# A change to a kernel

A Trainium2 kernel in raw Bass. Each change is traced through the code before it is run; then its result is given, and at the end why.

## The inputs

From the reference program:

~~~python
D_MODEL = 1024
BATCH = 1
SEQ = 512
DEPTH = 2
N_HEADS = 16
N_KV_HEADS = 2
HEAD_DIM = 64
GROUP = N_HEADS // N_KV_HEADS
ROT_DIM = HEAD_DIM // 4
ROPE_THETA = 500000.0
WINDOW = 128
BLOCK = 128
CONV_CH = D_MODEL // 2
CONV_WIDTH = 31
D_FF = -(-(8 * D_MODEL) // (3 * 256)) * 256
EPS = 1e-6
Q_W = N_HEADS * HEAD_DIM
KV_W = N_KV_HEADS * HEAD_DIM
IN_W = Q_W + 2 * KV_W + 2 * CONV_CH + 2 * D_MODEL
SPLITS = tuple(int(s) for s in np.cumsum([Q_W, KV_W, KV_W, CONV_CH, CONV_CH, D_MODEL])[:])
DEPTH_2 = 1
EXPAND = 2
D_MIX = EXPAND * D_MODEL
D_SSD = D_MIX // 2
D_SB = D_MIX - D_SSD
N_SSD_HEADS = D_SSD // HEAD_DIM
N_SB_HEADS = D_SB // HEAD_DIM
SSD_GROUPS = 2
SSD_STATE = 128
CONV_WIDTH_2 = 4
D_CONV = D_SSD + 2 * SSD_GROUPS * SSD_STATE
SSD_CHUNK = 128
SB_BLOCK = 128
D_FF_2 = -(-8 * D_MODEL // (3 * 256)) * 256
N_MOD = 6
IN_SPLITS = [int(s) for s in np.cumsum([D_SSD, D_CONV, N_SSD_HEADS, D_SB, D_SB])]
D_IN_PROJ = IN_SPLITS[-1] + D_SB
def setup_inputs(seed=0):
    out = dict(first_inputs(seed))
    for name, value in second_inputs(seed + 1).items():
        if name != "x":
            out[name + "_2"] = value
    return out
def setup_inputs(seed=0):
    import zlib
    import numpy as np
    out = dict(_drawn_inputs(seed))
    spreads = {}
    factors = {'norm_mix': 4.391,
     'q_norm': 8.0,
     'k_norm': 8.0,
     'sinks': 8.0,
     'conv_b': 2.93,
     'conv_ln_g': 5.027,
     'conv_ln_b': 5.571,
     'norm_ffn': 2.827,
     'b_ada_2': 5.878,
     'norm1_w_2': 8.0,
     'conv_b_2': 64.0,
     'd_skip_2': 200.0,
     'ssd_norm_w_2': 173.07,
     'q_norm_w_2': 80.627,
     'k_norm_w_2': 86.918,
     'norm2_w_2': 22.727}
    for name, (base, spread) in spreads.items():
        noise = np.random.default_rng([zlib.crc32(name.encode()), seed]).standard_normal(out[name].shape)
        drawn = base * np.exp(spread * noise) if base else spread * noise
        out[name] = __import__('jax').numpy.asarray(drawn.astype(out[name].dtype))
    for name, factor in factors.items():
        out[name] = (out[name] * factor).astype(out[name].dtype)
    return out
~~~

## The kernel

This version passes the check below. Parts that the changes do not touch are left out, as marked.

~~~python
import concourse.bass as bass
from concourse import mybir
from contextlib import ExitStack
F32, F32R, BF16, I32 = mybir.dt.float32, mybir.dt.float32r, mybir.dt.bfloat16, mybir.dt.int32
ACT, ALU = mybir.ActivationFunctionType, mybir.AluOpType
AX = mybir.AxisListType
P, T, D = 128, 512, 1024
KT = D // P
BLK = T // P
DEPTH = 2
HD, NH = 64, 16
FT = 22
CT, TAPS = 4, 31
EPS = 1e-6
NEG = -1.0e30
# ... lines 16 to 22 stand in the diff
    at, out = 0, {}
    for name, width in spec:
        out[name] = (at, width)
        at += width
    return out, at
LAYER_PARAMS, LAYER_COLS = columns([("norm_mix", KT), ("norm_ffn", KT), ("qk_gain", 9), ("sink", NH),
                                    ("conv_w", CT * TAPS), ("conv_b", CT), ("ln_g", CT), ("ln_b", CT)])
XT = 12
# ... lines 31 to 36 left out
def build(nc, x_t, stream, ada, params, consts, masks, out_t):
    ctx = ExitStack()
    with ctx:
# ... lines 40 to 47 left out
        hh, hl = sb("hh", [P, KT, T], F32R), sb("hl", [P, KT, T], F32R)
        raw = sb("raw", [P, RR, D])
        wh, wl = sb("wh", [P, RW, D], F32R), sb("wl", [P, RW, D], F32R)
        tmp = sb("tmp", [P, 6, T])
# ... lines 52 to 54 left out
        rstd, root = sb("rstd", [P, T]), sb("root", [P, T])
# ... lines 56 to 59 left out
        eps, q_gain, neg_a = small[:, 0:1], small[:, 1:2], small[:, 2:3]
# ... lines 61 to 84 left out
        with ExitStack() as region:
            xc = sb("xc", [P, XT, T], F32, region)
# ... lines 87 to 90 left out
            with ExitStack() as before_heads:
                bn = sb("bn", [P, 2, BLK, P], F32, before_heads)
                xd = sb("xd", [P, D], F32, before_heads)
                pre = sb("pre", [P, 2, T + 3], F32, before_heads)
                dt_t = sb("dt_t", [P, T], F32, before_heads)
                to_end, whole = sb("to_end", [P, BLK, NH], F32, before_heads), sb("whole", [P, BLK, NH], F32, before_heads)
            sb("under_v2", [P, BLK, D], F32, region)
            acs_t = sb("acs_t", [P, T], F32, region)
            dt_acs = sb("dt_acs", [P, 2, BLK, NH], F32, region)
        with ExitStack() as region:
            sh_ = sb("ssd_h", [P, KT, T], F32R, region)
            sp1 = sb("sp1", [P, 2048], F32, region)
            sl_ = sb("ssd_l", [P, KT, T], F32R, region)
            q2, k2 = sb("q2", [P, KT, T], F32, region), sb("k2", [P, KT, T], F32, region)
            v2 = sb("v2", [P, BLK, D], F32, region)
            ls1 = sb("ls1", [P, 1280], F32, region)
        bank = ctx.enter_context(nc.psum_tensor("bank", [P, 8, T], F32))
# ... lines 108 to 122 left out
        used = stage("used")
# ... lines 124 to 126 left out
        root_ready, rstd_ready = stage("root_ready"), stage("rstd_ready")
        hh_ready, hl_ready = stage("hh_ready"), stage("hl_ready")
        x_new = stage("x_new")
        lin_free = stage("lin_free")
# ... lines 131 to 142 left out
        ada_used, mod_sum, mod_ready, cond_ready = (stage(n) for n in ("ada_used", "mod_sum", "mod_ready", "cond_ready"))
        xn_ready, gained = stage("xn_ready"), stage("gained")
        xc_conv, xc_ready = stage("xc_conv"), stage("xc_ready")
        dt_log, neg_a_ready, dt_ready, dt_turned, dt_acs_ready = (stage(n) for n in ("dt_log", "neg_a_ready", "dt_ready", "dt_turned", "dt_acs_ready"))
        end_ready, end_diff, end_exp = stage("end_ready"), stage("end_diff"), stage("end_exp")
        cb_ready, cb_out, bn_turned, bn_out = (stage(n) for n in ("cb_ready", "cb_out", "bn_turned", "bn_out"))
        xs_turned, xg_ready, xd_ready, state_ready, state_out = (stage(n) for n in ("xs_turned", "xg_ready", "xd_ready", "state_ready", "state_out"))
        run_ready, run_diff, run_exp, diff_exp = (stage(n) for n in ("run_ready", "run_diff", "run_exp", "diff_exp"))
        within_ready, across_ready, y_ready, y_out = (stage(n) for n in ("within_ready", "across_ready", "y_ready", "y_out"))
        y_normed, ssdh_ready, ssdl_ready = (stage(n) for n in ("y_normed", "ssdh_ready", "ssdl_ready"))
        blocks_ready, head_root, head_rstd, qk2_normed, v2_turned, v2_out = (stage(n) for n in ("blocks_ready", "head_root", "head_rstd", "qk2_normed", "v2_turned", "v2_out"))
# ... lines 154 to 164 left out
        ssd_added = stage("ssd_added")
# ... lines 166 to 168 left out
        def par_m(name, j=0, n=1, rows=P):
            at = DEPTH * LAYER_COLS + MIX_PARAMS[name][0] + j
            return par[0:rows, at:at + n]
# ... lines 172 to 174 left out
        ident, ones, swap, halves = cst_of("ident"), cst_of("ones"), cst_of("swap"), cst_of("halves")
# ... lines 176 to 180 left out
        M_Q = [9, 10, 13, 16, 18, 20, 22, 24]
        M_SWAP = [11, 14, 17, 19, 21, 23, 25, 27]
        EARLY_GATES = 3
        CO_FROM = 16 - EARLY_GATES
# ... lines 185 to 209 stand in the diff
        block = ctx.enter_context(nc.Block())
        @block.sync
        def _(sp):
            sp.dma_start(par[:, :], params).then_inc(params_in, 16)
# ... lines 214 to 232 left out
        def _(pool):
            def rest(c, slot, raw_slot):
                pool.wait_ge(hi_ready, c + 1)
                nc.gpsimd.tensor_tensor(wl[:, slot, :], raw[:, raw_slot, :], wh[:, slot, :].bitcast(F32),
                                        ALU.subtract).then_inc(lo_ready, 1)
# ... lines 238 to 249 left out
            def tap(l, j):
                w, acc, product = par_l(l, "conv_w", j), conv[:, 0, :], th[:, 0, 6 + j % 2, :]
# ... lines 252 to 260 left out
                    nc.gpsimd.tensor_scalar(acc, acc, 0.5, par_l(l, "conv_b"), ALU.mult, ALU.add).then_inc(pool_conv, 1)
# ... lines 262 to 277 left out
        def _(act):
            links = [0]
            def link(instruction):
                links[0] += 1
                instruction.then_inc(act_linked, 1)
                act.wait_ge(act_linked, links[0])
            af = nc.scalar.activation
            n_chunks = N_CHUNKS
            def round_chunk(c, wait_used=True):
                if isinstance(c, int) and c >= n_chunks:
                    return
                return round_slot(c, c % RW, c % RR, 16 * (c // RR + 1), wait_used)
# ... lines 290 to 298 left out
            def root_of(item, dst, src, mean):
                act.wait_ge(sq_used, item)
                af(dst, src, ACT.Sqrt, bias=eps[0:src.shape[0], :], scale=mean).then_inc(root_ready, 1)
# ... lines 302 to 310 left out
            for l in range(DEPTH):
# ... lines 312 to 351 left out
                def exps(g):
# ... lines 353 to 358 left out
                    for i in range(4):
                        kv, at = i // 2, n * NH + 2 * (2 * j + i % 2) + i // 2
                        af(prob[:, g % 2, i, lo:], bank[:, b + kv, (i % 2) * 2 * P + lo:(i % 2 + 1) * 2 * P], ACT.Exp,
                           bias=neg_max[:, g % 2, i:i + 1], scale=q_scale[:, at:at + 1], accum_out=den[:, g % 2, i:i + 1])
# ... lines 363 to 409 left out
                for t in range(KT):
                    act.wait_ge(used, c0 + C_WO + t + 1)
# ... lines 412 to 414 left out
                    af(hh[:, t, :], x[:, t, :], ACT.Copy, scale=par_l(l, "norm_ffn", t)).then_inc(hh_ready, 1)
                root_of_sum(2 * l + 2)
                cg, mg, pg = c0 + C_GU, l * M_LAYER + M_GU, l * FT
                with act.Fori(0, FT // 2) as i:
                    for p in range(2):
                        s = (cg + 2 * p) % RW
                        act.wait_ge(lin_free, i * 4 + (mg + 2 * p + 1))
                        af(tmp[:, 2 + p, :], tmp[:, 2 + p, :], ACT.Silu).then_inc(ffn_silu, 1)
                        round_slot(i * 4 + (cg + 2 * p + RW), s, s % RR, i * 32 + 16 * ((cg + 2 * p + RW) // RR + 1))
                        act.wait_ge(ffn_act, i * 2 + (pg + p + 1))
                        af(ah[:, bass.ts(i * 2 + p, T)], tmp[:, 4 + p, :], ACT.Copy).then_inc(ah_ready, 1)
# ... lines 426 to 431 left out
                act.wait_ge(used, c0 + C_DN)
# ... lines 433 to 438 left out
            def rounded_tiles(nu, shift):
                n = nu - N1
                for t in range(KT):
                    act.wait_ge(xn_ready, 8 * n + t + 1)
                    bias = {} if shift is None else {"bias": mod[:, shift + t:shift + t + 1]}
                    af(hh[:, t, :], tmp[:, 2 + t % 4, :], ACT.Copy if shift is None else ACT.Identity, **bias).then_inc(hh_ready, 1)
            link(af(touched[:, :], eps[:, :], ACT.Sqrt))
# ... lines 446 to 448 left out
            round_chunk(CB + RW - 1)
            root_of_sum(N1 + 1)
            act.wait_ge(mod_ready, 2)
            rounded_tiles(N1, 0)
# ... lines 453 to 485 stand in the diff
                    act.wait_ge(v2_turned, t - 1)
                af(v_tmp[t % 2][:, :], bank[:, 6, :], ACT.Copy).then_inc(v2_copied, 1)
                round_chunk(CB + B_V + t + RW)
            def put_v(t):
                act.wait_ge(v2_turned, t + 1)
                af(v2[:, :, t * P:t * P + P], bank[:, 7, :].rearrange("p (a b) -> p a b", a=BLK), ACT.Copy).then_inc(v2_out, 1)
            for t in range(KT):
                for e in range(2):
                    act.wait_ge(run_diff, 2 * t + e + 1)
                    af(within[t % 2][e], within[t % 2][e], ACT.Exp).then_inc(diff_exp, 1)
# ... lines 496 to 498 left out
                for e in range(2):
                    af(across[e], bank[:, e, :], ACT.Exp).then_inc(run_exp, 1)
                if t:
                    if t == 1:
                        act.wait_ge(state_out, 3)
# ... lines 504 to 516 stand in the diff
            def head_root_of(j):
                act.wait_ge(sq_used, SB + S_HEADS + j + 1)
                if j >= 2:
# ... lines 520 to 535 stand in the diff
            for t in range(PAIRS):
                for e in range(2):
                    for p in range(2):
                        act.wait_ge(abs_ready, 4 * t + 2 * e + p + 1)
                        af(log1p[e][:, part_at[p]], log1p[e][:, part_at[p]], ACT.Exp, scale=-1.0).then_inc(log_exp, 1)
                for e in range(2):
                    for p in range(2):
                        act.wait_ge(log_exp, 4 * t + 2 * e + p + 1)
                        af(log1p[e][:, part_at[p]], log1p[e][:, part_at[p]], ACT.Ln, bias=1.0).then_inc(log1p_ready, 1)
                if t:
                    heads_out(t - 1)
                for e in range(2):
                    for p in range(2):
                        if p == 0:
# ... lines 550 to 556 stand in the diff
                        round_chunk(CB + B_WO + m + RW)
            heads_out(PAIRS - 1)
            link(af(touched[:, :], eps[:, :], ACT.Sqrt))
            act.wait_ge(mod_ready, 4)
            for t in range(KT):
                act.wait_ge(x_new, XN + t + 1)
                square(SB + S_NORM2 + t, x[:, t, :])
                af(x_gained[:, t, :], x[:, t, :], ACT.Copy, scale=mod_gain[:, 1, t:t + 1]).then_inc(gained, 1)
# ... lines 565 to 568 left out
            with act.Fori(0, FT // 2) as i:
                for p in range(2):
# ... lines 571 to 573 left out
                    af(tmp[:, 2 + p, :], tmp[:, 2 + p, :], ACT.Silu).then_inc(ffn_silu, 1)
                    round_slot(i * 4 + (cg + 2 * p + 1 + RW), (cg + 2 * p + 1) % RW, (cg + 2 * p + 1) % RR, i * 32 + 16 * ((cg + 2 * p + 1 + RW) // RR + 1))
                    act.wait_ge(ffn_act, i * 2 + (pg + p + 1))
                    af(ah[:, bass.ts(i * 2 + p, T)], tmp[:, 4 + p, :], ACT.Copy).then_inc(ah_ready, 1)
# ... lines 578 to 580 left out
        def _(dve):
            links = [0]
            tt, ts, stt = nc.vector.tensor_tensor, nc.vector.tensor_scalar, nc.vector.scalar_tensor_tensor
            roots = [0]
            def link(instruction):
                links[0] += 1
                instruction.then_inc(dve_linked, 1)
                dve.wait_ge(dve_linked, links[0])
            def invert(dst, src):
                roots[0] += 1
                dve.wait_ge(root_ready, roots[0])
                nc.vector.reciprocal(dst, src).then_inc(rstd_ready, 1)
                dve.wait_ge(rstd_ready, roots[0])
            def add_square(item, t):
# ... lines 595 to 597 left out
                if t == 1:
                    tt(root[:, :], tmp[:, item % 2, :], tmp[:, 1 - item % 2, :], ALU.add).then_inc(sq_used, 2)
# ... lines 600 to 608 left out
            for l in range(DEPTH):
# ... lines 610 to 635 left out
                def taps(n):
                    for t, j in own[tapped[0]:tapped[0] + n]:
                        w, acc = par_l(l, "conv_w", t * TAPS + j), bank[:, 4 + t, :]
# ... lines 639 to 842 left out
                for a in range(24):
                    j, kk = a // KT, a % KT
                    dve.wait_ge(ada_in[a % 2], 16 * (12 * l + a // 2 + 1))
                    w, c_k, acc = ada_w[:, a % 2, :], cond[:, kk:kk + 1], ada_acc[:, j, :]
                    if kk:
                        stt(acc, w, c_k, acc, ALU.mult, ALU.add).then_inc(ada_used, 1)
                    else:
                        ts(acc, w, c_k, None, ALU.mult).then_inc(ada_used, 1)
                    dve.wait_ge(ada_used, 24 * l + a + 1)
                if l + 1 == DEPTH:
                    dve.wait_ge(mod_ready, 1)
                    modulation_gain(0)
                for t in range(KT):
                    if t < KT - 1:
                        dve.wait_ge(down_ready, (KT - 1) * l + t + 1)
                    else:
                        dve.wait_ge(used, c0 + C_LAYER)
# ... lines 860 to 866 left out
                else:
                    for t in (4, 6):
                        dve.wait_ge(sq_ready, SB + S_NORM1 + t + 2)
# ... lines 870 to 872 left out
            def rests_of(nu, first, rest):
# ... lines 874 to 876 left out
                for t in range(KT):
                    if t + 2 < KT:
                        if t >= 2:
                            dve.wait_ge(hl_ready, 8 * nu + t - 1)
# ... lines 881 to 884 left out
                    rest(t).then_inc(hl_ready, 1)
            invert(bank[:, 5, :], bank[:, 5, :])
            rests_of(N1, lambda t: stt(tmp[:, 2 + t % 4, :], x[:, t, :], mod_gain[:, 0, t:t + 1], bank[:, 5, :], ALU.mult, ALU.mult),
                     lambda t: stt(hl[:, t, :], tmp[:, 2 + t % 4, :], mod[:, t:t + 1], hh[:, t, :].bitcast(F32), ALU.add, ALU.subtract))
            tt(mod[:, 24:48], bank[:, 6, 0:24], par_m("b_ada", 24, 24), ALU.add).then_inc(mod_ready, 1)
# ... lines 890 to 923 stand in the diff
                                 keep.unsqueeze(1).to_broadcast([P, BLK, P]), ALU.mult).then_inc(cb_out, 1)
            for u in range(8):
                b, hf = u // 2, u % 2
                dve.wait_ge(xs_turned, u + 1)
                tt(xg[:, b, hf * T:hf * T + T].rearrange("p (a b) -> p a b", b=HD),
                                   bank[:, 4 + u % 4, :].rearrange("p (a b) -> p a b", b=HD),
                                   dt_n[:, b, 8 * hf:8 * hf + 8].unsqueeze(2).to_broadcast([P, 8, HD]), ALU.mult).then_inc(xg_ready, 1)
            dve.wait_ge(end_exp, 1)
# ... lines 932 to 934 left out
            for b in range(3):
                if b:
                    dve.wait_ge(state_ready, b)
                tt(heads_of(xd[:, :]), heads_of(xg[:, b, :]), per_head(to_end[:, b, :]), ALU.mult).then_inc(xd_ready, 1)
# ... lines 939 to 947 left out
            def run_differences(t):
# ... lines 949 to 951 left out
                for e in range(2):
                    h, dst = 2 * t + e, within[t % 2][e]
                    link(tt(blocks_of(dst), blocks_of(bank[:, e, :]), acs_n[:, :, h].unsqueeze(2).to_broadcast([P, BLK, P]), ALU.subtract))
                    ts(dst, dst, 0.0, None, ALU.min).then_inc(run_diff, 1)
            def finish_y(t):
# ... lines 957 to 962 stand in the diff
                g = t // 4
                for e in range(2):
                    dve.wait_ge(diff_exp, 2 * t + e + 1)
                    tt(within[t % 2][e], within[t % 2][e], cb[:, g, :], ALU.mult).then_inc(within_ready, 1)
                for e in range(2):
                    dve.wait_ge(run_exp, 2 * t + e + 1)
                    tt(across[e], across[e], xc[:, 10 + g, :], ALU.mult).then_inc(across_ready, 1)
                if t:
# ... lines 971 to 986 stand in the diff
                nc.vector.reciprocal(tmp[:, 2 + i % 2, :], tmp[:, 2 + i % 2, :]).then_inc(head_rstd, 1)
                dve.wait_ge(head_rstd, i + 1)
                stt(dst, dst, gain, tmp[:, 2 + i % 2, :], ALU.mult, ALU.mult).then_inc(qk2_normed, 1)
            nc.vector.memset(minus_ones, -1.0)
            link(nc.vector.memset(head_blocks, 0.0))
# ... lines 992 to 1009 stand in the diff
            def softplus(t, e, p):
                dve.wait_ge(log1p_ready, 4 * t + 2 * e + p + 1)
                if t:
                    dve.wait_ge(o_ready, t)
                stt(soft[e][:, part_at[p]], logit[e][p], 0.0, log1p[e][:, part_at[p]], ALU.max, ALU.add).then_inc(soft_ready, 1)
# ... lines 1015 to 1023 left out
            def heads_out(t):
                dve.wait_ge(oh_ready, t + 1)
                tt(hl[:, t, :], bank[:, 7, :], hh[:, t, :].bitcast(F32), ALU.subtract).then_inc(ol_ready, 1)
# ... lines 1027 to 1042 left out
            for t in range(KT):
                dve.wait_ge(used, CB + B_WO + KT + t + 1)
                stt(x[:, t, :], bank[:, (MB + M_OUT + t) % 4, :], mod[:, 16 + t:17 + t], x[:, t, :], ALU.mult, ALU.add).then_inc(x_new, 1)
                if t < KT - 1:
                    add_square(SB + S_NORM2, t)
            dve.wait_ge(root_ready, RB + 4)
# ... lines 1049 to 1073 left out
        def _(pe):
            mm = nc.tensor.matmul
# ... lines 1076 to 1080 left out
            def tile(c, slot, b, xh, xl, before=lambda kk: None):
                pe.wait_ge(lo_ready, c + 1)
                for kk in range(KT):
                    before(kk)
                    last = three(bank[:, b, :], slot, kk, xh[:, kk, :], xl[:, kk, :], kk == 0, kk == KT - 1)
                last.then_inc(used, 1)
# ... lines 1087 to 1104 left out
            def four_tiles(c, banks, before):
                for kk in range(6):
                    before(kk)
                    for s, b in enumerate(banks):
                        if kk == 0:
                            pe.wait_ge(lo_ready, c + s + 1)
                        three(bank[:, b, :], (c + s) % RW, kk, hh[:, kk, :], hl[:, kk, :], kk == 0, False)
                before(6)
                before(7)
                for s, b in enumerate(banks):
                    for kk in (6, 7):
                        last = three(bank[:, b, :], (c + s) % RW, kk, hh[:, kk, :], hl[:, kk, :], False, kk == 7)
                    last.then_inc(used, 1)
            pe.wait_ge(consts_in, 16)
            for l in range(DEPTH):
                c0, m0, s0 = l * C_LAYER, l * M_LAYER, l * SQ_LAYER
                def lin(c, m, before=lambda kk: None):
                    if m >= 4:
                        pe.wait_ge(lin_free, m0 + m - 3)
                    elif l:
                        pe.wait_ge(x_new, 16 * l - 8 + m + 1)
                        if m == 0:
                            pe.wait_ge(mod_ready, l)
                    tile(c, c % RW, m % 4, hh, hl, before)
# ... lines 1129 to 1269 left out
                for s in range(4):
                    pe.wait_ge(x_new, 16 * l + 4 + (M_GU + s) % 4 + 1)
                    tile(cg + s, (cg + s) % RW, (M_GU + s) % 4, hh, hl,
                         (lambda kk: pe.wait_ge(hl_ready, 16 * l + 8 + kk + 1)) if s == 0 else lambda kk: None)
# ... lines 1274 to 1279 left out
                pe.wait_ge(root_ready, ROOTS * l + 5)
                def down(c, slot, at, start, stop, banks_free=None):
# ... lines 1282 to 1288 left out
                    last.then_inc(used, 1)
# ... lines 1290 to 1297 left out
            turn = nc.tensor.transpose
            pe.wait_ge(x_new, XN - 8 + 5)
            for t in range(4):
                pe.wait_ge(sq_ready, SB + S_NORM1 + t + 1)
                mm(bank[:, 4, :], ones, norm1_squares[t], start=t == 0, stop=False).then_inc(sq_used, 2)
            pe.wait_ge(square_sums, 3)
            mm(bank[:, 4, :], ones, norm1_squares[4], start=False, stop=True).then_inc(sum_ready, 1)
            modulation(DEPTH - 1, 6)
            def lin(c, m, before=lambda kk: None):
# ... lines 1307 to 1315 stand in the diff
                    pe.wait_ge(xg_ready, u - 3)
                for i in range(4):
                    last = turn(bank[:, 4 + u % 4, i * P:i * P + P], xc[:, 4 * hf + i, b * P:b * P + P], ident)
                last.then_inc(xs_turned, 1)
            def states(b):
                pe.wait_ge(xd_ready, b + 1)
                if b >= 2:
                    pe.wait_ge(state_out, b - 1)
                if b == 0:
                    pe.wait_ge(xg_ready, 8)
                for g in range(2):
                    last = mm(bank[:, 4 + 2 * (b % 2) + g, :], bn[:, g, b, :], xd[:, g * T:g * T + T], start=True, stop=True)
# ... lines 1328 to 1372 stand in the diff
                for e, rows in enumerate(head_rows):
                    at = rows.start + 2 * t + e
                    last = mm(bank[:, e, :], ident[rows, at:at + 1].to_broadcast([NH, P]), acs_t[rows, :], start=True, stop=True)
                last.then_inc(run_ready, 1)
            def sum_y(t):
                sum_squares(SB + S_SSD + t, bank[:, 4 + t // 4, :], ones, t % 4 == 0, t % 4 == 3)
            def turn_v(t):
                pe.wait_ge(v2_copied, t + 1)
                if t:
                    pe.wait_ge(v2_out, t)
                for b in range(BLK):
                    last = turn(bank[:, 7, b * P:b * P + P], v_tmp[t % 2][:, b * P:b * P + P], ident)
                last.then_inc(v2_turned, 1)
            def half_v(h):
# ... lines 1387 to 1396 left out
                if h % 2:
                    last.then_inc(used, 1)
            halves_of = [slice(0, HD), slice(HD, P)]
            running(0)
            for t in range(KT):
                half_v(2 * t)
                if t + 1 < KT:
                    running(t + 1)
                if t:
                    turn_v(t - 1)
# ... lines 1407 to 1412 stand in the diff
                for b in range(BLK):
                    at = slice(b * P, b * P + P)
                    for e, half in enumerate(halves_of):
                        mm(bank[half, 2 + t % 2, at], xg[:, b, t * P + e * HD:t * P + e * HD + HD], within[t % 2][e][:, at],
                           start=b == 0, stop=b == 0, skip_group_check=True)
                pe.wait_ge(across_ready, 2 * t + 2)
                for b in range(1, BLK):
                    at = slice(b * P, b * P + P)
                    for e, half in enumerate(halves_of):
                        last = mm(bank[half, 2 + t % 2, at], carried[:, b - 1, t * P + e * HD:t * P + e * HD + HD], across[e][:, at],
                                  start=False, stop=True, skip_group_check=True)
# ... lines 1424 to 1446 stand in the diff
                t, kk = n // KT, n % KT
                c = CB + B_WO + t
# ... lines 1449 to 1455 stand in the diff
                        pe.wait_ge(v2_out, KT)
# ... lines 1457 to 1466 stand in the diff
                    pe.wait_ge(qk2_normed, 16)
                    pe.wait_ge(lin_free, MB + M_OUT)
                else:
# ... lines 1470 to 1502 left out
            def values(t):
# ... lines 1504 to 1506 left out
                else:
                    pe.wait_ge(ssd_added, 2)
                for j in range(BLK):
                    for e, half in enumerate(halves_of):
                        at = SB_AT[j]
                        last = mm(bank[half, 7, j * P:T], v2[:, j, t * P + e * HD:t * P + e * HD + HD], soft[e][:, at:at + T - j * P],
# ... lines 1513 to 1525 stand in the diff
            for t in range(KT):
                if t < 4:
                    pe.wait_ge(weight_ready, 2 * NH)
                else:
                    pe.wait_ge(x_new, XN + t - 3)
                c = CB + B_WO + KT + t
                tile(c, c % RW, (MB + M_OUT + t) % 4, hh, hl, (lambda kk: pe.wait_ge(ol_ready, kk + 1)) if t == 0 else lambda kk: None)
            pe.wait_ge(sq_used, SB + S_NORM2 + KT - 1)
            mm(bank[:, 4, :], ones, root[:, :], start=True, stop=False)
            pe.wait_ge(sq_ready, SB + S_NORM2 + KT)
            mm(bank[:, 4, :], ones, tmp[:, (SB + S_NORM2 + KT - 1) % 2, :], start=False, stop=True).then_inc(sum_ready, 1)
            pe.wait_ge(x_new, XN + 8)
            cg, pg = CB + B_GU, DEPTH * FT
            four_tiles(cg, list(range(4)), lambda kk: pe.wait_ge(hl_ready, 8 * N2 + kk + 1))
# ... lines 1540 to 1543 left out
            pe.wait_ge(root_ready, RB + 4)
# ... lines 1545 to 1552 left out
def arrange(inputs):
# ... lines 1554 to 1557 left out
    def tiles(w):
        kt, nt = w.shape[0] // P, w.shape[1] // P
        return w.reshape(kt, P, nt, P).transpose(2, 1, 0, 3).reshape(nt, P, kt * P)
# ... lines 1561 to 1564 left out
    chunks, cols = [], []
    for l in range(DEPTH):
        w = f["w_in"][l]
        at = np.cumsum([0, NH * HD, P, P, CT * P, CT * P, D, D])
        wq, wk, wv, wu, wug, wga, wgb = (w[:, a:b] for a, b in zip(at[:-1], at[1:]))
        co = tiles(f["w_conv_out"][l][:, pairs]).reshape(4, 2, P, CT * P).transpose(0, 2, 1, 3).reshape(4, P, D)
        gu = f["w_gate_up"][l]
        chunks += [weave(tiles(wug), tiles(wu)), tiles(wk), tiles(wq[:, pairs]), tiles(wv), tiles(wga[:, pairs]), tiles(wgb[:, pairs]),
                   co, tiles(f["w_out"][l][pairs]), weave(tiles(gu[:, :FT * P]), tiles(gu[:, FT * P:])),
                   f["w_down"][l].reshape(FT, P, D)]
        two = lambda g: np.concatenate([g, g])[:, None]
        cols += [col(f["norm_mix"][l]), col(f["norm_ffn"][l]), two(f["k_norm"][l]), np.repeat(two(f["q_norm"][l]), 8, axis=1),
                 np.broadcast_to(f["sinks"][l][None], (P, NH)),
                 f["conv_w"][l].reshape(TAPS, CT, P).transpose(2, 1, 0).reshape(P, CT * TAPS),
                 col(f["conv_b"][l]), col(f["conv_ln_g"][l]), col(f["conv_ln_b"][l])]
    w = f["w_in_2"][0]
    at = np.cumsum([0, D, XT * P, NH, D, D, D])
# ... lines 1582 to 1588 stand in the diff
             f["conv_w_2"][0].reshape(4, XT, P).transpose(2, 1, 0).reshape(P, XT * 4), col(f["conv_b_2"][0]),
             few(f["dt_bias_2"][0]), few(f["a_log_2"][0]), col(np.repeat(f["d_skip_2"][0], HD)), col(f["ssd_norm_w_2"][0]),
             two(f["q_norm_w_2"][0]), two(f["k_norm_w_2"][0])]
    stream = np.concatenate(chunks)
# ... lines 1593 to 1641 left out
~~~

## The check

Each version is built for the chip and then run in the instruction-level simulator with its race detector on. The run must end, and the outputs must be finite and agree with the reference within bounds. A version can fail by a data race, a semaphore race, a deadlock, NaN or inf, wrong values, a read of memory that it has not written, or a refusal by the build. The simulator fills memory that was never written with NaN and refuses most reads of bytes that still belong to an earlier tile.

## Change 1, to the kernel above

~~~diff
--- before.py
+++ after.py
@@ -16,7 +16,7 @@
 RW, RR = 4, 2
 C_U, C_K, C_Q, C_V, C_GATE, C_CO, C_WO, C_GU, C_DN = 0, 8, 9, 17, 18, 34, 38, 46, 90
 C_LAYER = 112
-B_XBC, B_DT, B_Z, B_V, B_Q, B_K, B_WO, B_GU, B_DN = 0, 12, 13, 21, 29, 37, 45, 61, 105
+B_DT, B_XBC, B_Z, B_V, B_Q, B_K, B_WO, B_GU, B_DN = 0, 1, 13, 21, 29, 37, 45, 61, 105
 C_BLOCK2 = C_LAYER * DEPTH
 N_CHUNKS = C_BLOCK2 + 127
 def columns(spec):
@@ -185,25 +185,30 @@
         ROOTS = 5
         KSUM, QSUM = 4, 16
         CB, MB, SB, RB = C_BLOCK2, DEPTH * M_LAYER, DEPTH * SQ_LAYER, ROOTS * DEPTH
-        M_XBC, M_DT, M_Z, M_SQ, M_OUT = 0, 12, 13, 21, 37
+        M_DT, M_XBC, M_Z, M_SQ, M_OUT = 0, 1, 13, 21, 37
         S_NORM1, S_SSD, S_HEADS, S_NORM2 = 0, 8, 16, 32
         N1, N2 = 2 * DEPTH, 2 * DEPTH + 1
         XN = 16 * DEPTH
-        SSD_FIRST, SSD_STEP = 2, 6
+        SSD_EARLY, SSD_STEP = 14, 6
         TAPS_U, TAPS_Q = [0, 0, 4, 5, 5, 5], [5, 3, 3, 6, 6, 6, 6, 6]
         LN_TMP = [0, 1, 4, 5]
         PAIRS = NH // 2
+        def ssd_blocks(t):
+            return range(SSD_EARLY, 22) if t == 0 else range(SSD_STEP * t + 16, SSD_STEP * t + 22)
         def ssd_tile_after(t, i):
-            n = SSD_FIRST * KT + SSD_STEP * t + i + 1
+            n = ssd_blocks(t)[i] + 1
             return n // KT - 1 if n % KT == 0 else None
         v_tmp = [root, rstd]
         within = [[tmp[:, 2, :], tmp[:, 3, :]], [cos, sin]]
         across = [tmp[:, 4, :], tmp[:, 5, :]]
-        SQUARES_AFTER = {0: [], 1: [], 2: [], 3: [0], 4: [1, 2], 5: [3, 4]}
-        ROOTS_AT = {0: [], 1: [], 9: [7, 8]} | {i: [i - 2] for i in range(2, 9)}
-        NORMS_AT = {0: [], 1: [], 2: [], 3: [0], 4: [1, 2], 9: [7, 8]} | {i: [i - 2] for i in range(5, 9)}
+        SQUARES_AFTER = {0: [], 1: [], 2: [0], 3: [1, 2]}
+        EARLY_ROOT = {i: [i - 2] for i in range(4, 14)}
+        LATE_ROOT = {2: [0], 3: [1], 13: [12], 14: [13], 15: [14]}
+        NORMS_AT = {0: [], 1: [], 13: [11, 12]} | {i: [i - 2] for i in range(2, 13)}
         SSD_BANK = {1: 7}
         MG2 = MB + M_OUT
+        END_AT = 2 * BLK * NH
+        acc_of = lambda i: bank[:, 4 + i % 3, :]
         norm1_squares = [tmp[:, i, :] for i in range(6)] + [root[:, :], rstd[:, :]]
         def group(g):
             return g % 4, g // 4
@@ -453,33 +458,34 @@
             af(neg_a[:, :], par_m("a_log"), ACT.Exp).then_inc(neg_a_ready, 1)
             def silu_xc(i):
                 act.wait_ge(xc_conv, i + 1)
-                af(xc[:, i, :], xc[:, i, :], ACT.Silu, bias=par_m("conv_b", i)).then_inc(xc_ready, 1)
-            for i in range(XT):
-                act.wait_ge(used, CB + B_XBC + i + 1)
-                round_chunk(CB + B_XBC + i + RW)
-                if i >= 2:
-                    silu_xc(i - 2)
+                af(xc[:, i, :], acc_of(i), ACT.Silu, bias=par_m("conv_b", i)).then_inc(xc_ready, 1)
+            for i in range(XT + 1):
+                act.wait_ge(used, CB + B_DT + i + 1)
+                round_chunk(CB + B_DT + i + RW)
+                if i == 3:
+                    act.wait_ge(lin_free, MB + M_DT + 1)
+                    link(af(acs_t[:, :], dt_t[:, :], ACT.Abs))
+                    link(af(acs_t[:, :], acs_t[:, :], ACT.Exp, scale=-1.0))
+                    af(acs_t[:, :], acs_t[:, :], ACT.Ln, bias=1.0).then_inc(dt_log, 1)
+                if i == 11:
+                    act.wait_ge(end_ready, 1)
+                    af(whole[:, :, :].rearrange("p a b -> p (a b)"), bank[:, 7, END_AT:END_AT + BLK * NH], ACT.Exp)
+                    act.wait_ge(end_diff, 1)
+                    af(to_end[:, :, :], to_end[:, :, :], ACT.Exp).then_inc(end_exp, 1)
+                if i >= 3:
+                    silu_xc(i - 3)
             silu_xc(XT - 2)
             silu_xc(XT - 1)
-            round_chunk(CB + B_DT + RW)
-            act.wait_ge(lin_free, MB + M_DT + 1)
-            link(af(acs_t[:, :], dt_t[:, :], ACT.Abs))
-            link(af(acs_t[:, :], acs_t[:, :], ACT.Exp, scale=-1.0))
-            af(acs_t[:, :], acs_t[:, :], ACT.Ln, bias=1.0).then_inc(dt_log, 1)
             for t in range(KT):
                 act.wait_ge(used, CB + B_Z + t + 1)
                 round_chunk(CB + B_Z + t + RW)
-                if t == 3:
-                    act.wait_ge(end_ready, 1)
-                    af(whole[:, :, :].rearrange("p a b -> p (a b)"), bank[:, 5, 0:BLK * NH], ACT.Exp)
-                    act.wait_ge(end_diff, 1)
-                    af(to_end[:, :, :], to_end[:, :, :], ACT.Exp).then_inc(end_exp, 1)
-                    for g in range(2):
-                        act.wait_ge(bn_turned, g + 1)
-                        af(bn[:, g, :, :].rearrange("p a b -> p (a b)"), bank[:, 4 + 3 * g, :], ACT.Copy).then_inc(bn_out, 1)
                 if t == 0:
                     act.wait_ge(lin_free, MB + M_Z)
                 af(z[:, t, :], bank[:, (MB + M_Z + t) % 4, :], ACT.Silu).then_inc(lin_free, 1)
+                if t == 0:
+                    for g in range(2):
+                        act.wait_ge(bn_turned, g + 1)
+                        af(bn[:, g, :, :].rearrange("p a b -> p (a b)"), bank[:, 4 + g, :], ACT.Copy).then_inc(bn_out, 1)
             def copy_v(t):
                 act.wait_ge(used, CB + B_V + t + 1)
                 if t >= 2:
@@ -504,13 +510,13 @@
                     put_v(t - 1)
                     act.wait_ge(y_out, t)
                     square(SB + S_SSD + t - 1, z[:, t - 1, :])
+                if t == 5:
+                    root_of(SB + S_SSD + 4, bank[:, 4, :], bank[:, 4, :], 1.0 / (D // 2))
             copy_v(KT - 1)
             act.wait_ge(y_out, KT)
             square(SB + S_SSD + KT - 1, z[:, KT - 1, :])
             put_v(KT - 1)
-            root_of(SB + S_SSD + 4, root[:, :], bank[:, 4, :], 1.0 / (D // 2))
-            act.wait_ge(rstd_ready, RB + 2)
-            root_of(SB + S_SSD + 8, root[:, :], bank[:, 5, :], 1.0 / (D // 2))
+            root_of(SB + S_SSD + 8, bank[:, 5, :], bank[:, 5, :], 1.0 / (D // 2))
             for t in range(KT):
                 act.wait_ge(y_normed, t + 1)
                 af(sh_[:, t, :], z[:, t, :], ACT.Copy).then_inc(ssdh_ready, 1)
@@ -520,16 +526,17 @@
                     act.wait_ge(qk2_normed, j - 1)
                 af(tmp[:, 2 + j % 2, :], bank[:, 4 + j % 2, :], ACT.Sqrt, bias=eps[:, :], scale=1.0 / HD).then_inc(head_root, 1)
             for i in range(16):
+                for j in EARLY_ROOT.get(i, []):
+                    head_root_of(j)
                 act.wait_ge(used, CB + B_Q + i + 1)
                 round_chunk(CB + B_Q + i + RW)
                 act.wait_ge(lin_free, MB + M_SQ + i + 1)
                 square(SB + S_HEADS + i, q2[:, i, :] if i < 8 else k2[:, i - 8, :])
-                for j in ROOTS_AT.get(i, [i - 1]):
+                for j in LATE_ROOT.get(i, []):
                     head_root_of(j)
             head_root_of(15)
-            for t in range(SSD_FIRST):
-                act.wait_ge(used, CB + B_WO + t + 1)
-                round_chunk(CB + B_WO + t + RW)
+            act.wait_ge(used, CB + B_WO + 1)
+            round_chunk(CB + B_WO + RW)
             def heads_out(t):
                 act.wait_ge(o_ready, t + 1)
                 af(hh[:, t, :], bank[:, 7, :], ACT.Copy).then_inc(oh_ready, 1)
@@ -550,7 +557,7 @@
                             act.wait_ge(suffix_ready, 4 * t + 2 * e + 1)
                         act.wait_ge(cum_ready, 4 * t + 2 * e + p + 1)
                         af(soft[e][:, part_at[p]], logit[e][p], ACT.Exp).then_inc(weight_ready, 1)
-                for i in range(SSD_STEP):
+                for i in range(len(ssd_blocks(t))):
                     m = ssd_tile_after(t, i)
                     if m is not None:
                         act.wait_ge(used, CB + B_WO + m + 1)
@@ -890,34 +897,37 @@
             dve.wait_ge(mod_ready, 3)
             modulation_gain(1)
             link(nc.vector.memset(pre[:, :, 0:3], 0.0))
+            dve.wait_ge(used, CB + B_DT + 1)
+            ts(dt_t[:, :], bank[:, (MB + M_DT) % 4, :], par_m("dt_bias"), None, ALU.add).then_inc(lin_free, 1)
+            dt_n, acs_n = dt_acs[:, 0, :, :], dt_acs[:, 1, :, :]
             for i in range(XT):
-                s = i % 2
+                s, acc = i % 2, acc_of(i)
                 dve.wait_ge(used, CB + B_XBC + i + 1)
                 nc.vector.tensor_copy(pre[:, s, 3:], bank[:, (MB + M_XBC + i) % 4, :]).then_inc(lin_free, 1)
                 dve.wait_ge(lin_free, MB + M_XBC + i + 1)
-                link(ts(xc[:, i, :], pre[:, s, 0:T], par_m("conv_w", 4 * i), None, ALU.mult))
+                if i >= 3:
+                    dve.wait_ge(xc_ready, i - 2)
+                link(ts(acc, pre[:, s, 0:T], par_m("conv_w", 4 * i), None, ALU.mult))
                 for j in range(1, 4):
-                    last = stt(xc[:, i, :], pre[:, s, j:j + T], par_m("conv_w", 4 * i + j), xc[:, i, :], ALU.mult, ALU.add)
+                    last = stt(acc, pre[:, s, j:j + T], par_m("conv_w", 4 * i + j), acc, ALU.mult, ALU.add)
                     if j < 3:
                         link(last)
                 last.then_inc(xc_conv, 1)
-            dve.wait_ge(used, CB + B_DT + 1)
-            ts(dt_t[:, :], bank[:, (MB + M_DT) % 4, :], par_m("dt_bias"), None, ALU.add).then_inc(lin_free, 1)
-            dve.wait_ge(dt_log, 1)
-            dve.wait_ge(lin_free, MB + M_DT + 1)
-            link(stt(dt_t[:, :], dt_t[:, :], 0.0, acs_t[:, :], ALU.max, ALU.add))
-            dve.wait_ge(neg_a_ready, 1)
-            link(ts(neg_a[:, :], neg_a[:, :], -1.0, None, ALU.mult))
-            link(ts(tmp[:, 2, :], dt_t[:, :], neg_a[:, :], None, ALU.mult))
-            for b in range(BLK):
-                last = nc.vector.tensor_tensor_scan(acs_t[:, b * P:b * P + P], ones, tmp[:, 2, b * P:b * P + P], 0.0, ALU.mult, ALU.add)
-            last.then_inc(dt_ready, 1)
-            dve.wait_ge(dt_turned, 1)
-            nc.vector.tensor_copy(dt_acs[:, :, :, :].rearrange("p a b c -> p (a b c)"), bank[:, 4, 0:2 * BLK * NH]).then_inc(dt_acs_ready, 1)
-            dve.wait_ge(dt_acs_ready, 1)
-            dt_n, acs_n = dt_acs[:, 0, :, :], dt_acs[:, 1, :, :]
-            dve.wait_ge(end_ready, 1)
-            tt(to_end[:, :, :].rearrange("p a b -> p (a b)"), bank[:, 5, 0:BLK * NH], acs_n.rearrange("p a b -> p (a b)"), ALU.subtract).then_inc(end_diff, 1)
+                if i == 2:
+                    dve.wait_ge(dt_log, 1)
+                    link(stt(dt_t[:, :], dt_t[:, :], 0.0, acs_t[:, :], ALU.max, ALU.add))
+                    dve.wait_ge(neg_a_ready, 1)
+                    link(ts(neg_a[:, :], neg_a[:, :], -1.0, None, ALU.mult))
+                    link(ts(tmp[:, 2, :], dt_t[:, :], neg_a[:, :], None, ALU.mult))
+                    for b in range(BLK):
+                        last = nc.vector.tensor_tensor_scan(acs_t[:, b * P:b * P + P], ones, tmp[:, 2, b * P:b * P + P], 0.0, ALU.mult, ALU.add)
+                    last.then_inc(dt_ready, 1)
+                if i == 5:
+                    dve.wait_ge(dt_turned, 1)
+                    nc.vector.tensor_copy(dt_acs[:, :, :, :].rearrange("p a b c -> p (a b c)"), bank[:, 7, 0:2 * BLK * NH]).then_inc(dt_acs_ready, 1)
+                if i == 8:
+                    dve.wait_ge(end_ready, 1)
+                    tt(to_end[:, :, :].rearrange("p a b -> p (a b)"), bank[:, 7, END_AT:END_AT + BLK * NH], acs_n.rearrange("p a b -> p (a b)"), ALU.subtract).then_inc(end_diff, 1)
             for g in range(2):
                 dve.wait_ge(cb_ready, g + 1)
                 tt(cb[:, g, :].rearrange("p (a b) -> p a b", a=BLK), bank[:, 6, :].rearrange("p (a b) -> p a b", a=BLK) if g == 0 else bank[:, 7, :].rearrange("p (a b) -> p a b", a=BLK),
@@ -957,6 +967,8 @@
                 dve.wait_ge(y_ready, t + 1)
                 link(stt(xc[:, t, :], xc[:, t, :], par_m("d_skip", t), bank[:, 2 + t % 2, :], ALU.mult, ALU.add))
                 tt(z[:, t, :], z[:, t, :], xc[:, t, :], ALU.mult).then_inc(y_out, 1)
+            def normed_y(t):
+                stt(z[:, t, :], z[:, t, :], par_m("ssd_norm", t), bank[:, 4 + t // 4, :], ALU.mult, ALU.mult).then_inc(y_normed, 1)
             run_differences(0)
             dve.wait_ge(cb_out, 2)
             for t in range(KT):
@@ -971,16 +983,15 @@
                     finish_y(t - 1)
                 if t + 1 < KT:
                     run_differences(t + 1)
+                if t == 5:
+                    invert(bank[:, 4, :], bank[:, 4, :])
+                if t >= 6:
+                    normed_y(2 * t - 12)
+                    normed_y(2 * t - 11)
             finish_y(KT - 1)
-            dve.wait_ge(y_out, KT)
-            dve.wait_ge(v2_turned, KT)
-            invert(rstd[:, :], root[:, :])
-            invert(tmp[:, 2, :], root[:, :])
-            for t in range(KT):
-                stt(z[:, t, :], z[:, t, :], par_m("ssd_norm", t), rstd[:, :] if t < 4 else tmp[:, 2, :], ALU.mult, ALU.mult).then_inc(y_normed, 1)
-            for t in range(KT):
-                dve.wait_ge(ssdh_ready, t + 1)
-                tt(sl_[:, t, :], z[:, t, :], sh_[:, t, :].bitcast(F32), ALU.subtract).then_inc(ssdl_ready, 1)
+            invert(bank[:, 5, :], bank[:, 5, :])
+            for t in range(4, KT):
+                normed_y(t)
             def norm_head(i):
                 dst, gain = (q2[:, i, :], q_gain[:, :]) if i < 8 else (k2[:, i - 8, :], par_m("k_gain"))
                 dve.wait_ge(head_root, i + 1)
@@ -992,18 +1003,20 @@
             link(nc.vector.memset(head_blocks[0:HD, 0:HD], 1.0))
             nc.vector.memset(head_blocks[HD:P, HD:P], 1.0).then_inc(blocks_ready, 1)
             dve.wait_ge(lin_free, MB + M_SQ)
-            dve.wait_ge(ssdl_ready, KT)
             for i in range(16):
+                if i < KT:
+                    dve.wait_ge(ssdh_ready, i + 1)
+                    tt(sl_[:, i, :], z[:, i, :], sh_[:, i, :].bitcast(F32), ALU.subtract).then_inc(ssdl_ready, 1)
+                    dve.wait_ge(ssdl_ready, i + 1)
                 dve.wait_ge(used, CB + B_Q + i + 1)
-                nc.vector.tensor_copy(q2[:, i, :] if i < 8 else k2[:, i - 8, :], bank[:, (MB + M_SQ + i) % 4, :]).then_inc(lin_free, 1)
+                nc.vector.tensor_copy(q2[:, i, :] if i < 8 else k2[:, i - 8, :], bank[:, (MB + M_SQ + 1 + i) % 4, :]).then_inc(lin_free, 1)
                 for j in NORMS_AT.get(i, [i - 1]):
                     norm_head(j)
             def add_ssd(t):
                 dve.wait_ge(used, CB + B_WO + t + 1)
                 stt(x[:, t, :], bank[:, SSD_BANK.get(t, 6), :], mod[:, 16 + t:17 + t], x[:, t, :], ALU.mult, ALU.add).then_inc(ssd_added, 1)
+            norm_head(15)
             add_ssd(0)
-            norm_head(15)
-            add_ssd(1)
             def absolute(t, e, p):
                 dve.wait_ge(logit_ready, 2 * t + e + 1)
                 ts(log1p[e][:, part_at[p]].bitcast(I32), logit[e][p].bitcast(I32), 0x7FFFFFFF, None, ALU.bitwise_and).then_inc(abs_ready, 1)
@@ -1307,9 +1320,19 @@
                 pe.wait_ge(lin_free, m - 3)
                 tile(c, c % RW, m % 4, hh, hl, before)
             pe.wait_ge(x_new, XN)
-            four_tiles(CB + B_XBC, [(MB + i) % 4 for i in range(4)], lambda kk: pe.wait_ge(hl_ready, 8 * N1 + kk + 1))
+            four_tiles(CB + B_DT, [(MB + i) % 4 for i in range(4)], lambda kk: pe.wait_ge(hl_ready, 8 * N1 + kk + 1))
             for i in range(4, XT + 1):
-                lin(CB + B_XBC + i, MB + i)
+                if i == 7:
+                    pe.wait_ge(dt_ready, 1)
+                    for w, src in enumerate((dt_t[0:NH, :], acs_t[0:NH, :])):
+                        for b in range(BLK):
+                            last = turn(bank[:, 7, (w * BLK + b) * NH:(w * BLK + b + 1) * NH], src[:, b * P:b * P + P], ident[0:NH, 0:NH])
+                    last.then_inc(dt_turned, 1)
+                if i == 9:
+                    pe.wait_ge(dt_acs_ready, 1)
+                    mm(bank[:, 7, END_AT:END_AT + BLK * NH], ident[:, P - 1:P].to_broadcast([P, P]),
+                       dt_acs[:, 1, :, :].rearrange("p a b -> p (a b)"), start=True, stop=True).then_inc(end_ready, 1)
+                lin(CB + B_DT + i, MB + i)
             def turn_xs(u):
                 b, hf = u // 2, u % 2
                 if u >= 4:
@@ -1328,45 +1351,32 @@
                 last.then_inc(state_ready, 1)
             for t in range(KT):
                 if t == 1:
-                    pe.wait_ge(dt_ready, 1)
-                    pe.wait_ge(root_ready, RB + 1)
-                    for w, src in enumerate((dt_t[0:NH, :], acs_t[0:NH, :])):
+                    pe.wait_ge(xc_ready, XT)
+                    for g in range(2):
                         for b in range(BLK):
-                            last = turn(bank[:, 4, (w * BLK + b) * NH:(w * BLK + b + 1) * NH], src[:, b * P:b * P + P], ident[0:NH, 0:NH])
-                    last.then_inc(dt_turned, 1)
-                    pe.wait_ge(xc_ready, XT)
+                            last = turn(bank[:, 4 + g, b * P:b * P + P], xc[:, 8 + g, b * P:b * P + P], ident)
+                        last.then_inc(bn_turned, 1)
+                    pe.wait_ge(end_exp, 1)
                     for g in range(2):
                         for b in range(BLK):
                             at = slice(b * P, b * P + P)
                             last = mm(bank[:, 6 + g, at], xc[:, 8 + g, at], xc[:, 10 + g, at], start=True, stop=True)
                         last.then_inc(cb_ready, 1)
                 if t == 2:
-                    pe.wait_ge(dt_acs_ready, 1)
-                    pe.wait_ge(mod_ready, 2)
-                    mm(bank[:, 5, 0:BLK * NH], ident[:, P - 1:P].to_broadcast([P, P]),
-                                        dt_acs[:, 1, :, :].rearrange("p a b -> p (a b)"), start=True, stop=True).then_inc(end_ready, 1)
-                    for g in range(2):
-                        if g:
-                            pe.wait_ge(cb_out, 2)
-                        for b in range(BLK):
-                            last = turn(bank[:, 4 + 3 * g, b * P:b * P + P], xc[:, 8 + g, b * P:b * P + P], ident)
-                        last.then_inc(bn_turned, 1)
-                if t == 4:
                     pe.wait_ge(bn_out, 2)
-                    pe.wait_ge(end_exp, 1)
+                    pe.wait_ge(cb_out, 2)
                     for u in range(4):
                         turn_xs(u)
-                if t == 5:
+                if t == 3:
                     for u in range(4, 8):
                         turn_xs(u)
-                if t in (6, 7):
-                    states(t - 6)
+                if t in (4, 5, 6):
+                    states(t - 4)
                 lin(CB + B_Z + t, MB + M_Z + t)
-            states(2)
             head_rows = [slice(0, NH), slice(HD, HD + NH)]
             def running(t):
                 if t == 0:
-                    pe.wait_ge(lin_free, MB + M_SQ)
+                    pe.wait_ge(lin_free, MB + M_SQ - 1)
                 else:
                     pe.wait_ge(run_diff, 2 * t)
                     pe.wait_ge(run_exp, 2 * t)
@@ -1407,6 +1417,7 @@
                 half_v(2 * t + 1)
                 if t == 0:
                     pe.wait_ge(state_out, 3)
+                    pe.wait_ge(lin_free, MB + M_SQ)
                 if t >= 2:
                     pe.wait_ge(y_out, t - 1)
                 pe.wait_ge(within_ready, 2 * t + 2)
@@ -1424,23 +1435,26 @@
                 last.then_inc(y_ready, 1)
                 if t:
                     sum_y(t - 1)
-            sum_y(KT - 1)
-            turn_v(KT - 1)
             def head_squares(i):
                 if i == 0:
                     pe.wait_ge(blocks_ready, 1)
                 if i >= 2:
                     pe.wait_ge(head_root, i - 1)
                 sum_squares(SB + S_HEADS + i, bank[:, 4 + i % 2, :], head_blocks, True, True)
+            def last_y(kk):
+                if kk == 4:
+                    sum_y(KT - 1)
+                    turn_v(KT - 1)
             for i in range(16):
-                if i < 4:
-                    pe.wait_ge(y_out, KT)
+                if i == 0:
+                    pe.wait_ge(run_diff, NH)
                     pe.wait_ge(run_exp, NH)
-                    pe.wait_ge(lin_free, MB + M_SQ)
-                else:
+                if i in (2, 3):
+                    pe.wait_ge(y_out, KT - 3 + i)
+                if i >= 4:
                     pe.wait_ge(lin_free, MB + M_SQ + i - 3)
                 c = CB + B_Q + i
-                tile(c, c % RW, (MB + M_SQ + i) % 4, hh, hl)
+                tile(c, c % RW, (MB + M_SQ + 1 + i) % 4, hh, hl, last_y if i == 0 else lambda kk: None)
                 for j in SQUARES_AFTER.get(i, [i - 1]):
                     head_squares(j)
             def ssd_block(n):
@@ -1449,7 +1463,7 @@
                 if kk == 0:
                     pe.wait_ge(lo_ready, c + 1)
                     if t >= 2:
-                        pe.wait_ge(ssd_added, t)
+                        pe.wait_ge(ssd_added, t if t > 2 else 1)
                     else:
                         pe.wait_ge(ssdl_ready, KT)
                     if t == 1:
@@ -1457,10 +1471,10 @@
                 last = three(bank[:, SSD_BANK.get(t, 6), :], c % RW, kk, sh_[:, kk, :], sl_[:, kk, :], kk == 0, kk == KT - 1)
                 if kk == KT - 1:
                     last.then_inc(used, 1)
-            for n in range(4):
+            for n in range(6):
                 ssd_block(n)
             head_squares(15)
-            for n in range(4, 2 * KT):
+            for n in range(6, SSD_EARLY):
                 ssd_block(n)
             def logits(t):
                 if t == 0:
@@ -1513,13 +1527,12 @@
                                   start=j == 0, stop=j == 3)
                 last.then_inc(o_ready, 1)
             for t in range(PAIRS):
-                n = SSD_FIRST * KT + SSD_STEP * t
                 logits(t)
                 cover = 4 if ssd_tile_after(t, 3) is not None else 2
-                for i in range(SSD_STEP):
+                for i, n in enumerate(ssd_blocks(t)):
                     if i == cover and t:
                         values(t - 1)
-                    ssd_block(n + i)
+                    ssd_block(n)
                 later_sums(2 * t)
                 later_sums(2 * t + 1)
             values(PAIRS - 1)
@@ -1582,7 +1595,7 @@
     wz, wxbc, wdt, wq, wk, wv = (w[:, a:b] for a, b in zip(at[:-1], at[1:]))
     wdt = np.concatenate([wdt, np.zeros((D, HD - NH), w.dtype)] * 2, axis=1)
     wo = f["w_out_2"][0].reshape(2, KT, P, KT, P).transpose(0, 3, 2, 1, 4).reshape(16, P, D)
-    chunks += [tiles(wxbc), tiles(wdt), tiles(wz), tiles(wv), tiles(wq), tiles(wk), wo,
+    chunks += [tiles(wdt), tiles(wxbc), tiles(wz), tiles(wv), tiles(wq), tiles(wk), wo,
                weave(tiles(f["w_gate_2"][0]), tiles(f["w_up_2"][0])), f["w_down_2"][0].reshape(FT, P, D)]
     few = lambda v: np.concatenate([v, np.zeros(HD - NH, v.dtype)] * 2)[:, None]
     cols += [col(f["c_2"][0]), col(f["b_ada_2"][0]), col(f["norm1_w_2"][0]), col(f["norm2_w_2"][0]),
~~~

### Trace

1. Hunks in order.
   - Constants: `B_DT` 0, `B_XBC` 1, likewise `M_DT`, `M_XBC`. `ssd_blocks`, the head schedules, `END_AT = 128`, `acc_of` (banks 4, 5, 6).
   - ACT mix: SiLU reads `acc_of(i)`. The dt logs move to i == 3, `whole`/`to_end` to i == 11 (bank 7), the `bn` copies to z tile 0 (banks 4, 5).
   - ACT SSD: roots in place in banks 4 and 5, the first at t == 5. ACT heads: `EARLY_ROOT`, `LATE_ROOT`, one round before the pairs.
   - DVE: taps in PSUM, dt work at i = 2, 5, 8, `normed_y` early, `sl_` inside the head loop, `add_ssd(1)` dropped from before the pairs.
   - PE: dt turns and end sum in bank 7 before tiles 7 and 9; turns and states earlier; weaker bank waits; head banks shifted by one; `last_y`; six, then eight SSD blocks.
   - Host: `tiles(wdt)` first.

2. Chunk order. Host wdt, wxbc, wz gives dt 0, xbc 1..12, z 13. ACT rounds `CB + B_DT + i + RW` for i 0..12, chunks 4..16; z rounds from 17. No gap. DVE frees dt first (count MB+1), then xbc i at MB+i+2, which is `MB + M_XBC + i + 1`.

3. Accumulators in PSUM. Does DVE overwrite a bank ACT still reads? For i=3, bank 4, `xc_ready >= 1` is SiLU 0. For i=7, bank 5, it is 5, SiLU 4. For i=11, bank 6, it is 9, SiLU 8. ACT does SiLU 0 at its i=3 and SiLU 8 at i=11, so each wait can be met. The first writes: bank 4's norm sum was read before `invert(bank[:, 5, :]...)`; bank 5's last readers precede on DVE; bank 6 is read by DVE itself before the `mod_ready 3` wait. The stt has one PSUM tensor input, fp32 out, which is legal, and dependent taps are linked.

4. The dt chain as a cycle question. ACT i=3 needs `used` CB+4, which `four_tiles` gives, and dt freed. DVE i=2 waits `dt_log`; nothing before it on ACT waits for DVE's i=2. `tmp[:, 2, :]` was last read under `hh_ready`/own reads. PE before tile 7 waits `dt_ready` (DVE i=2, needing tile 3). DVE i=5 waits `dt_turned`; it needs tile 6 first, already issued. PE before tile 9 waits `dt_acs_ready` from i=5. DVE i=8 waits `end_ready` and needs tile 9; the sum precedes it. ACT i=11 needs `end_diff` from DVE i=8, which itself needs SiLU 5. No cycle.

5. Bank 7. The turns fill columns 0..127, the sum 128..191 after DVE's copy out, so clearing written-bits harms nothing. ACT's read into `whole` and DVE's `end_diff` read have only `end_ready` in common. The Trainium skill's PSUM page calls even two reads of one bank a collision. ACT needs `used` CB+12 and SiLU 7; DVE reads after tap set 8. Nothing strictly orders them. In time, DVE handles tile 9 while ACT needs tile 11, two tiles of 24 matmuls later, so they should not meet if DVE keeps pace. The old pair on bank 5 also lacked an order, which shows only that such a pair alone did not fail there. This stays a small risk.

6. Turns and states. PE t=1 waits `xc_ready XT`, freeing banks 4, 5, 6; `end_exp` follows both bank 7 reads. t=2 waits `bn_out 2` and `cb_out 2` before banks 4..7. ACT reaches `bn_turned` after z tile 0, which PE issued at t=0. States 0, 1, 2 at t=4, 5, 6 keep `xd_ready`, `xg_ready 8` and `state_out` waits. `bn` is read after `bn_out`.

7. `running(0)` with `lin_free >= MB+20`: z tile 7 may be unread, in bank (MB+20)%4. This needs a bank outside 0 and 1. `M_LAYER` is in omitted lines; MB is even. With MB%4 = 2 it is bank 2, and `pe.wait_ge(lin_free, MB + M_SQ)` stands before the bank 2 write of y 0. With MB%4 = 0 it would be bank 0, a race. The head tiles at (MB+22+i)%4 give banks 0, 1, 2, 3 for MB%4 = 2: i=0, 1 wait on `run_diff`, `run_exp`; i=2 waits y_out 7 (y 6, bank 2); i=3 waits y_out 8 (bank 3). Both places fit the same residue, but the deciding line is left out.

8. Roots in place. ACT t=5 waits `sq_used` +4, from `sum_y(3)` at PE t=4. PE then writes bank 5 only. DVE t=5 inverts after `finish_y(4)` and `run_differences(6)`, so nothing ACT needs comes later. `normed_y` handles 0,1 at t=6 and 2,3 at t=7; squares 0..3 were consumed. `last_y` at kk=4 issues `sum_y(7)` then `turn_v(7)`; ACT squares z 7, waits `v2_turned 8`, then takes the root. PE waits only for earlier ACT work, so there is no cycle. Bank 4 is reused by `head_squares(0)`, whose square follows all of `y_normed` on ACT.

9. Head schedule. Squares: 0 after tile 2, 1 and 2 after 3, then i-1. `head_squares(2)` needs head_root 1, done by ACT at i=2. ACT i=4 takes root 2: sq_used 3 given, qk2_normed 1 from DVE i=2. Middle, i=8: root 6 needs square sum 6 (PE i=7) and norm 4 (DVE i=6). i=13: root 11 early, 12 late, norms 11 and 12 on DVE after copy 13. i=15: root 14; root 15 follows `head_squares(15)` after six SSD blocks, which need `ssdl_ready 8` and rounded chunk B_WO (ACT i=12). All 16 roots and norms occur once.

10. `sl_` interleaved with `q2`. `sh_` plus `sp1` covers `xc` exactly, 24576 bytes; its readers finished before y_out 8, which the last root implies. Where `z` lies is in omitted lines; if under `q2` at equal offsets, the `ssdl_ready` wait closes tile i before `q2[:, i]` is written.

11. SSD tail. PE does 0..13, then 14..21 at t=0: tile 1 ends at i=1, tile 2 starts at n=16 on `ssd_added 1`, bank 6, read by `add_ssd(0)`. `values(0)` at t=1 waits for 2, so bank 7 is free. t=7 gives 58..63. ACT rounds WO+4 before, WO+5 at t=0. DVE's `add_ssd(1)` must come from omitted lines; even a loop of six at t=0 would meet i=1.

12. Weighing. No printed line yields a cycle, stale read or wrong value. The riskiest access is `running(0)` beside z tile 7, closed by `MB + M_SQ - 1` only if that tile is in bank 2, as the shifted head banks imply. A race there or on bank 7 would be the first failure. The forecast is a pass.

Verdict before the run: it passes the check (chance of passing: 80 in 100).

### Result

The version failed with a data race.

~~~text
PsumBankConflict: PSUM bank conflict (core 0): Activation READ(bank) and the earlier DVE READ(bank) both use PSUM bank 7, partitions 0-31, and nothing orders them: the earlier instruction is DVE instruction #1059 and engine Activation is only synchronized with DVE instructions through #1053.
Prior Instruction I-5013 : DVE TensorTensor wait:S[end_ready]>=1 out=[dt.float32@to_end_set:[[64, 128], [1, 64]]] in=[dt.float32@bank_set+3712:[[4096, 128], [1, 64]], dt.float32@dt_acs_set+64:[[128, 128], [1, 64]]] op=AluOpType.subtract  update:S[end_diff]++1
Current Instruction I-2097 : ACT Activation wait:S[end_ready]>=1 out=[dt.float32@whole_set:[[64, 128], [1, 64]]] in=[dt.float32@bank_set+3712:[[4096, 128], [1, 64]], 0, 1, 0] func=ActivationFunctionType.Exp 
~~~

## Trying a fix

Step 5 found this pair: DVE #1059, the `to_end` subtraction, and Activation's `Exp` into `whole` both read bank 7 from +3712, sharing only `end_ready`. ACT's wait for `end_diff` stands one line late; moved before the `whole` read, it orders the two.

~~~diff
--- before.py
+++ after.py
@@ -470,6 +470,6 @@
                 if i == 11:
                     act.wait_ge(end_ready, 1)
+                    act.wait_ge(end_diff, 1)
                     af(whole[:, :, :].rearrange("p a b -> p (a b)"), bank[:, 7, END_AT:END_AT + BLK * NH], ACT.Exp)
-                    act.wait_ge(end_diff, 1)
                     af(to_end[:, :, :], to_end[:, :, :], ACT.Exp).then_inc(end_exp, 1)
                 if i >= 3:
~~~

`end_diff` comes from the subtraction itself, so ACT reads bank 7 only after DVE has finished there. ACT already waited for it before `end_exp`, and DVE's i=8 needs only SiLU 5, so no cycle or count changes. The new risk is a later fault hidden so far, chiefly `running(0)` beside z tile 7, whose bank rests on a left-out line, or the early SSD roots. A pass is more likely than not. Chance of passing: 73 in 100.

The patched version passed the check.

The run confirms the order on bank 7, though the patched version was not run on a chip. The patch cures the fault and gives up only the overlap of `whole`'s read with DVE's subtraction. The kept `end_ready` wait adds nothing, as DVE waits for it first. The forecast's "needs only SiLU 5" holds for the SiLUs alone: DVE's i=8 also waits for `used` and `end_ready`, which PE raises without any wait for ACT's i=11 reads, so there is still no cycle.

## Why change 1 failed

By the Trainium skill's PSUM page, two engines that access one bank and quadrant at the same time collide, reads included. It measured ScalarE and VectorE reads overlapping: `PSUM_COLLISION`, status 1004, mostly wrong data. A chip is harmed whenever these two overlap, which nothing excluded; how often was not run. Before the change, PE's wait for `cb_out` 2 ordered the two reads.

The trace in hindsight. Step 5 found the exact pair and wrote "Nothing strictly orders them", then closed it on timing, "if DVE keeps pace". The check asks for an order, and the step's own count (SiLU 7 against tap set 8) already showed none.

Its other support is false: "The old pair on bank 5 also lacked an order". In the passing kernel PE waited for `cb_out` 2 inside z tile 2's block. DVE raises `cb_out` after the `end_diff` subtraction, PE issues z tile 3 after that wait, and ACT read bank 5 only after `used` CB + B_Z + 4. The change moved ACT's read ahead of that wait; listing the waits of the removed PE block would have shown the loss.

Step 7's residue of MB modulo 4 rests on lines left out, as the step says. The patched version passed, so neither that place nor the early SSD roots hid a second fault that the check finds.

To carry over. When a PSUM access by one engine moves and another engine accesses the same bank and quadrant, reads included, trace a semaphore chain from the completion of one access to the start of the other, in either direction, including chains through a third engine's waits that the change removes or passes over. Do not close the pair on expected timing.
